# A change to a kernel

A Trainium2 kernel in raw Bass. Each change is traced through the code before it is run; then its result is given, and at the end why.

## The inputs

From the reference program:

~~~python
D_MODEL = 1024
BATCH = 1
SEQ = 256
DEPTH = 1
N_MEM = 256
N_HEADS_A = 8
HEAD_DIM_A = 64
WIDTH_A = N_HEADS_A * HEAD_DIM_A
DILATED_PATTERNS = ((128, 1), (512, 4), (2048, 16))
N_HEADS_B = 8
QK_NOPE_DIM = 64
QK_ROPE_DIM = 32
V_DIM_B = 64
WIDTH_B = N_HEADS_B * V_DIM_B
Q_LORA_RANK = 256
KV_LORA_RANK = 128
ROPE_THETA = 10000.0
MIX_WIDTH = WIDTH_A + WIDTH_B
IN_PROJ_WIDTH = 3 * WIDTH_A + Q_LORA_RANK + KV_LORA_RANK + QK_ROPE_DIM
NUM_BUCKETS = 32
MAX_DISTANCE = 1024
N_HEADS_MEM = 4
HEAD_DIM_MEM = D_MODEL // N_HEADS_MEM
N_EXPERTS = 32
TOP_K = 4
D_EXPERT = D_MODEL
SWIGLU_LIMIT = 7.0
SWIGLU_ALPHA = 1.702
EXPERT_BLOCK = 256
Q_BLOCK = 128
EPS = 1e-6
NEG_INF = -1e30
kernel_name = "hybrid_dilated_mla_moe_encoder"
_drawn_inputs = setup_inputs
def setup_inputs(seed: int = 0) -> dict:
    key = jax.random.key(seed)
    ks = jax.random.split(key, 32)
    f32 = jnp.float32
    L = DEPTH
    def nrm(k, shape, scale):
        return jax.random.normal(k, shape, f32) * scale
    def gain(k, shape):
        return 1.0 + 0.05 * jax.random.normal(k, shape, f32)
    x = nrm(ks[0], (BATCH, SEQ, D_MODEL), 1.0)
    mem = nrm(ks[1], (BATCH, N_MEM, D_MODEL), 1.0)
    positions = (jnp.arange(SEQ, dtype=jnp.int32)[None, :]
                 + jax.random.randint(ks[2], (BATCH, 1), 0, 1024, dtype=jnp.int32))
    return {
        "x": x,
        "mem": mem,
        "positions": positions,
        "g_mix": gain(ks[3], (L, D_MODEL)),
        "w_in": nrm(ks[4], (L, D_MODEL, IN_PROJ_WIDTH), D_MODEL ** -0.5),
        "g_q_a": gain(ks[5], (L, Q_LORA_RANK)),
        "w_q_b": nrm(ks[6], (L, Q_LORA_RANK, N_HEADS_B * (QK_NOPE_DIM + QK_ROPE_DIM)), Q_LORA_RANK ** -0.5),
        "g_kv_a": gain(ks[7], (L, KV_LORA_RANK)),
        "w_kv_b": nrm(ks[8], (L, KV_LORA_RANK, N_HEADS_B * (QK_NOPE_DIM + V_DIM_B)), KV_LORA_RANK ** -0.5),
        "rel_bias": nrm(ks[9], (NUM_BUCKETS, N_HEADS_A), 0.5),
        "g_out_a": gain(ks[10], (L, WIDTH_A)),
        "g_out_b": gain(ks[11], (L, WIDTH_B)),
        "w_o": nrm(ks[12], (L, MIX_WIDTH, D_MODEL), MIX_WIDTH ** -0.5),
        "g_xattn": gain(ks[13], (L, D_MODEL)),
        "g_mem": gain(ks[14], (L, D_MODEL)),
        "w_mq": nrm(ks[15], (L, D_MODEL, D_MODEL), D_MODEL ** -0.5),
        "w_mkv": nrm(ks[16], (L, D_MODEL, 2 * D_MODEL), D_MODEL ** -0.5),
        "w_mo": nrm(ks[17], (L, D_MODEL, D_MODEL), D_MODEL ** -0.5),
        "g_moe": gain(ks[18], (L, D_MODEL)),
        "w_router": nrm(ks[19], (L, D_MODEL, N_EXPERTS), D_MODEL ** -0.5),
        "b_router": nrm(ks[20], (L, N_EXPERTS), 0.01),
        "w_gate_up": nrm(ks[21], (L, N_EXPERTS, D_MODEL, 2 * D_EXPERT), D_MODEL ** -0.5),
        "b_gate_up": nrm(ks[22], (L, N_EXPERTS, 2 * D_EXPERT), 0.02),
        "w_down": nrm(ks[23], (L, N_EXPERTS, D_EXPERT, D_MODEL), D_EXPERT ** -0.5),
        "b_down": nrm(ks[24], (L, N_EXPERTS, D_MODEL), 0.02),
        "g_final": gain(ks[25], (D_MODEL,)),
    }
def setup_inputs(seed=0):
    import zlib
    import numpy as np
    out = dict(_drawn_inputs(seed))
    spreads = {}
    factors = {'g_xattn': 3.959, 'g_mem': 2.746, 'b_gate_up': 6.829, 'b_down': 7.861, 'b_router': 3.597}
    for name, (base, spread) in spreads.items():
        noise = np.random.default_rng([zlib.crc32(name.encode()), seed]).standard_normal(out[name].shape)
        drawn = base * np.exp(spread * noise) if base else spread * noise
        out[name] = __import__('jax').numpy.asarray(drawn.astype(out[name].dtype))
    for name, factor in factors.items():
        out[name] = (out[name] * factor).astype(out[name].dtype)
    return out
~~~

## The kernel

This version passes the check below. Parts that the changes do not touch are left out, as marked.

~~~python
import concourse.bass as bass
from concourse import mybir
from contextlib import ExitStack
import numpy as np
P = 128
D = 1024
SEQ = 256
TT = SEQ // P
KC = D // P
HEADS, DH = 8, 64
WA = HEADS * DH
QL, KVL = 256, 128
ROPE, NOPE = 32, 64
DQB = NOPE + ROPE
ZW = 3 * WA + QL + KVL + ROPE
ZN = ZW // 4
# ... lines 17 to 25 stand in the diff
NCH = NGU + NDN
NSLOT = 12
LEAD = 2
PAIRED = range(7, 27)
QUARTERED = range(NSLOT, NSLOT + NCH + 2)
LAST_UP, LAST_DOWN = (NE - 1) * NCH + NGU - 1, NE * NCH - 1
# ... lines 32 to 36 left out
LIMIT, ALPHA = 7.0, 1.702
# ... lines 38 to 42 left out
C_ID = 0
C_UP = C_ID + P
C_IOTA = C_UP + P
C_EXP = C_IOTA + SEQ
C_STEP = C_EXP + NE
C_FREQ = C_STEP + 1
C_MOD = C_FREQ + ROPE // 2
C_ITEM = C_MOD + NE
C_END = C_ITEM + NITEM
G_MIX, G_X, G_MEM, G_MOE, G_OUT, G_QA, G_KVA = 0, 8, 16, 24, 32, 40, 42
# ... lines 53 to 55 left out
def shape_constants():
# ... lines 57 to 59 left out
    for t in range(TT):
        off = np.arange(SEQ)[None, :] - (t * P + p)[:, None]
# ... lines 62 to 71 left out
def encoder_kernel(nc, x, xT, mem, memT, pos, pos_col, posk, consts, log_counts, w_in, w_q_b, w_kv_b, rel_cur, rel_prev, w_o,
# ... lines 73 to 75 left out
    i32, u32 = mybir.dt.int32, mybir.dt.uint32
# ... lines 77 to 80 left out
    with ctx:
        def sb(name, cols, dt=f32):
            return ctx.enter_context(nc.sbuf_tensor(name, [P, cols], dt))
# ... lines 84 to 86 left out
        cst = sb("cst", C_END)
        gain = work[:, FRONT - G_END:FRONT]
        ones_bf = cst[:, C_UP:C_UP + P // 2].bitcast(bf16)
        up_bf = sb("up_bf", P, bf16)
        stat = sb("stat", 218)
        one = sb("one", 1)
        trig = sb("trig", 6 * 32)
        def region(r, lo, n):
            return ring[:, r * SLOT + lo:r * SLOT + lo + n]
        def col_area(lo, n):
            return work[:, FRONT + 0 + lo:FRONT + 0 + lo + n]
        def pair_area(lo, n):
            return region(11, lo, n)
        def turn_area(lo, n):
            return work[:, FRONT + 2048 + lo:FRONT + 2048 + lo + n]
# ... lines 102 to 105 left out
        def spl(ap, t):
            return ap.rearrange("p (t d) -> p t d", t=t)
# ... lines 108 to 121 left out
        def down_rows(j, f):
            return slot(j + NGU + f // (2 * ROWS))[:, f % (2 * ROWS) * D:(f % (2 * ROWS) + 1) * D]
        def over(ap, shape):
            return ap.to_broadcast(shape)
        ident = cst[:, C_ID:C_ID + P]
        def win(k, lo=0, n=ZW):
# ... lines 128 to 150 left out
        nT_flat = col_area(0, KC * SEQ)
        nT = spl(nT_flat, KC)
        oT = oT_m = nT
        xgT = gate_s = col_area(0, 512)
# ... lines 155 to 161 stand in the diff
        kT96 = spl(pair_area(2048, HEADS * SEQ), HEADS)
        up_s = h_s = extra_area(0, 512)
        bgu = turn_area(0, D).bitcast(bf16)
        bdn = turn_area(0, D)[96:96 + NE, :]
        g_row = region(NE * NCH % NSLOT, 0, D)
        spare = turn_area(0, TT * D)
        qT_a = spl(turn_area(0, 4 * SEQ), 4)
# ... lines 169 to 177 stand in the diff
        NPAIR, NSET = HEADS, 3
        score = [prob_area(i * 1024, 1024).rearrange("p (g t k) -> p g t k", g=2, t=TT) for i in range(NSET)]
        probT = region(6, 0, 2048).rearrange("p (j g m q) -> p j g m q", j=2, g=2, m=TT)
# ... lines 181 to 189 left out
        quad = ctx.enter_context(nc.psum_tensor("quad", [P, 2048], f32))
        bank = [quad[:, 512 * i:512 * (i + 1)] for i in range(4)]
# ... lines 192 to 210 left out
        S = {n: ctx.enter_context(nc.semaphore(n)) for n in names}
# ... lines 212 to 218 left out
        small = turn_area(1988, 47)
# ... lines 220 to 222 left out
        nmax0, esum, ersum, total_f = small[:, 40:42], small[:, 42:44], small[:, 44:46], small[:, 46:47]
        mask_bf = rt[:, 64:64 + NE].bitcast(bf16).rearrange("p (t n) -> p t n", t=TT)
        unset = rt2(96, NE)
# ... lines 226 to 238 stand in the diff
                    for i, n in enumerate(NORMS)}
        nwt = st(112, 4)
        NU = 2 * HEADS * TT
        nmax, den, rden = st(116, NU), st(148, NU), st(180, NU)
        brow = trig[:, 160:192]
        poscol, poscol_i = region(6, 3888, TT), region(6, 3890, TT).bitcast(i32)
# ... lines 245 to 255 left out
        block = ctx.enter_context(nc.Block())
        @block.sync
        def _(sp):
# ... lines 259 to 264 left out
            for k in range(2, KC):
# ... lines 266 to 269 left out
                if k == 3:
                    sp.dma_start(cst[:, :], consts).then_inc(S["ld_cst"], 16)
# ... lines 272 to 283 left out
            def load_chunk(j):
                e, c = divmod(j, NCH)
                src = wgu[c // 2, :, e, :] if c < NGU else wdn[0, :, e, :]
                sp.dma_start(slot(j), src[:, c % 2 * SLOT:(c % 2 + 1) * SLOT]).then_inc(ld_slot[j % NSLOT], 16)
            def load_quarter(j, q, landed):
                e, c = divmod(j, NCH)
                src = wgu[c // 2, :, e, :] if c < NGU else wdn[0, :, e, :]
                lo = c % 2 * SLOT + q * D
                sp.dma_start(slot(j)[:, q * D:(q + 1) * D], src[:, lo:lo + D]).then_inc(landed, 16)
# ... lines 293 to 326 left out
            def refill_in_quarters(j, lasts):
                e, c = divmod(j - NSLOT, NCH)
                for q in range(4):
                    if q < 3:
                        sp.wait_ge(S["parts_used"], lasts[e] * 3 * NCH + (3 * c + q + 1))
# ... lines 332 to 334 left out
            def slot_free(j, lasts):
                e, c = divmod(j - NSLOT, NCH)
                sp.wait_ge(S["chunks_used"], lasts[e] * NCH + (c + 1))
            sp.wait_ge(S["counts_ready"], 1)
            lasts = {0: sp.value_load(last0_i[0:1, :], min_val=0, max_val=NITEM - 1)}
            for e in range(LEAD, NE):
                if e == LEAD + 1:
                    sp.wait_ge(S["ends_ready"], 1)
                if e > LEAD:
                    lasts = {e - LEAD: last_of(e - LEAD)}
                for j in range(e * NCH, (e + 1) * NCH):
                    if pair_first(j):
                        slot_free(j + 1, lasts)
                        src = wgu[j % NCH // 2, :, e, :] if j % NCH < NGU else wdn[0, :, e, :]
                        sp.dma_start(slot_pair(j), src).then_inc(ld_slot[j % NSLOT], 16)
# ... lines 350 to 368 left out
        def _(act):
# ... lines 370 to 394 left out
            act.activation(trig[:, 0:64], trig[:, 64:128], ACT.Sin).then_inc(S["sin_ready"], 1)
            def mem_columns(k):
# ... lines 397 to 400 left out
                act.activation(nT[:, k, :], memT_flat[:, k * SEQ:(k + 1) * SEQ], ACT.Copy,
                               scale=gain[:, G_MEM + k:G_MEM + k + 1]).then_inc(S["mT_ready"], 1)
# ... lines 403 to 406 left out
            for i in range(0, 8, 2):
                act.wait_ge(S["z_mm"], i + 1)
                act.activation(z[:, i // 4, (i % 4) * ZN:(i % 4 + 1) * ZN], bank[i][:, 0:ZN], ACT.Copy,
                               scale=stats_of["x"][3][:, i // 4:i // 4 + 1]).then_inc(S["z_act"], 1)
# ... lines 411 to 421 left out
            def mem_keys(j, b):
                act.wait_ge(S["kT_mm"], j + 1)
                act.activation(kT_mem[:, 2 * j:2 * j + 2, :], spl(bank[b][:, :], 2), ACT.Copy).then_inc(S["kT_ready"], 1)
            def mem_values_out(j, b):
                act.wait_ge(S["v_mm"], j + 1)
                t, n = divmod(j, 2)
                act.activation(v_mem[:, t, n * 512:(n + 1) * 512], bank[b][:, :], ACT.Copy,
                               scale=stats_of["mem"][3][:, t:t + 1]).then_inc(S["v_ready"], 1)
# ... lines 430 to 432 left out
            for j in range(4):
                act.wait_ge(S["qb_mm"], j + 1)
                t, n = divmod(j, 2)
                act.activation(qb[:, t, n * 384:(n + 1) * 384], bank[j][:, 0:384], ACT.Copy,
                               scale=stats_of["z"][3][:, t:t + 1]).then_inc(S["qb_ready"], 1)
            for j in range(2):
                act.wait_ge(S["aT_mm"], j + 1)
                act.activation(qT_a[:, 2 * j:2 * j + 2, :], spl(bank[j][:, :], 2), ACT.Copy,
                               scale=-DH ** -0.5).then_inc(S["qTa_ready"], 1)
# ... lines 442 to 446 left out
            for j in range(4):
                act.wait_ge(S["q96_mm"], j + 1)
                act.activation(qT96[0:DQB, 2 * j:2 * j + 2, :], spl(bank[j][0:DQB, :], 2), ACT.Copy,
                               scale=DQB ** -0.5).then_inc(S["q96_ready"], 1)
            for j in range(4):
                act.wait_ge(S["k96_mm"], j + 1)
                act.activation(kT96[0:DQB, 2 * j:2 * j + 2, :], spl(bank[4 + j][0:DQB, :], 2), ACT.Copy).then_inc(S["k96_ready"], 1)
            def exponentials(c):
# ... lines 455 to 457 left out
                for g in range(2):
                    for t in range(TT):
                        u = 4 * c + 2 * g + t
                        src = score[c % NSET][:, g, t, :] if c < 4 else score_banks[:, c % 2, g, t, :]
                        ins = act.activation(score[c % NSET][:, g, t, :], src, ACT.Exp, bias=nmax[:, u:u + 1],
                                             scale=-1.0 if c < 4 else 1.0, accum_out=den[:, u:u + 1])
                ins.then_inc(S["e_ready"], 1)
            def transposed(c):
# ... lines 466 to 468 left out
                act.activation(probT[:, c % 2, 0, :, :], spl(bank[4][:, :], 2), ACT.Copy).then_inc(S["pT_act"], 1)
            def pair_out(c):
                act.wait_ge(S["pv_mm"], c + 1)
                o = bank[PV_BANKS[c]][:, 0:SEQ]
                act.activation(oT[:, c, :], o, ACT.Copy, scale=gain[:, G_OUT + c:G_OUT + c + 1]).then_inc(S["oT_ready"], 1)
                dst = square_s[:, c % 2, :] if c % 4 else square_sum[:, c // 4, :]
                if c >= 2 and (c - 2) % 4:
                    act.wait_ge(S["oss_pool"], sums_through(c - 2))
                act.activation(dst, o, ACT.Square).then_inc(S["osq_ready"], 1)
# ... lines 478 to 494 left out
            for j in range(4):
                act.wait_ge(S["qm_mm"], j + 1)
                act.activation(qT_m[:, 2 * j:2 * j + 2, :], spl(bank[4 + j][:, :], 2), ACT.Copy,
                               scale=MDH ** -0.5).then_inc(S["qm_ready"], 1)
            def mem_transposed(v):
# ... lines 500 to 502 left out
                act.activation(probT_m[:, v % 2, :, :], spl(bank[2 + v % 2][:, :], 2), ACT.Copy).then_inc(S["pmT_ready"], 1)
            def mem_out(v):
                act.wait_ge(S["om_mm"], v + 1)
                act.activation(oT_m[:, 2 * v:2 * v + 2, :], spl(bank[4 + v % 2][:, :], 2), ACT.Copy).then_inc(S["om_ready"], 1)
            act.wait_ge(S["rs_ready"], SCALES["h"])
            for u in range(MH * TT):
# ... lines 509 to 511 left out
                act.activation(prob_m[:, u % NL, :], bank[(0, 1, 6, 7)[u % 4]][:, 0:SEQ], ACT.Exp, bias=nm8[:, u:u + 1],
                               scale=stats_of["h"][3][:, u % TT:u % TT + 1],
# ... lines 514 to 522 left out
            def half_squared(t, n):
                act.wait_ge(S["h2_ready"], 2 * t + n + 1)
                act.activation(square_late[n], h[:, t, n * 512:(n + 1) * 512], ACT.Square, scale=D ** -0.5,
# ... lines 526 to 528 left out
                act.activation(stats_of["h2"][2][:, t:t + 1], stats_of["h2"][1][:, t:t + 1], ACT.Sqrt).then_inc(S["root_ready"], 1)
            for t in range(TT):
# ... lines 531 to 539 stand in the diff
                               accum_out=esum[:, t:t + 1])
                act.activation(ex[:, t, :], lg[:, t, :], ACT.Exp, bias=nmax0[:, t:t + 1]).then_inc(S["gate_e"], 1)
            act.wait_ge(S["gathered"], 1)
            for i in range(2):
                act.activation(xg_s[:, 256 * i:256 * (i + 1)], bank[2][:, 256 * i:256 * (i + 1)], ACT.Copy).then_inc(S["xg_copied"], 1)
            act.wait_ge(S["gtT_mm"], 1)
# ... lines 546 to 563 stand in the diff
            act.activation(spare[:, 0:512], bank[4][:, :], ACT.Square, scale=D ** -0.5,
                           accum_out=ss[:, 0:1]).then_inc(S["f_sq"], 1)
            act.wait_ge(S["y_done"], 2)
            act.activation(col_area(0, D), y_banks[:, D:2 * D], ACT.Square, scale=D ** -0.5,
# ... lines 568 to 570 left out
            act.activation(h[:, 0, 512:D], bank[5][:, :], ACT.Copy, scale=rs[:, 0:1]).then_inc(S["f_scaled"], 1)
        @block.gpsimd
        def _(pool):
            pool.wait_ge(S["mem_row_out"], 1)
            for j in range(4):
                pool.wait_ge(S["kT_ready"], j + 1)
                pool.tensor_tensor(kT_mem[:, 2 * j:2 * j + 2, :], kT_mem[:, 2 * j:2 * j + 2, :],
                                   over(mem_row.unsqueeze(1), [P, 2, SEQ]), ALU.mult).then_inc(S["kT_scaled"], 1)
            for c in range(NPAIR):
                if c % 4:
# ... lines 581 to 583 left out
                    pool.tensor_tensor(square_sum[:, c // 4, :], square_sum[:, c // 4, :], square_s[:, c % 2, :],
                                       ALU.add).then_inc(S["oss_pool"], 1)
            pool.wait_ge(S["wm_mm"], 5)
            pool.memset(o_s, 0.0).then_inc(S["out_copied"], 1)
            pool.memset(gsel, 0.0).then_inc(S["gsel_ready"], 1)
# ... lines 589 to 592 left out
        def _(dve):
            links = [0]
            def link(ins):
                links[0] += 1
                ins.then_inc(S["vec_chain"], 1)
                dve.wait_ge(S["vec_chain"], links[0])
            def mean_square(of, n, width):
                ss, ms = stats_of[of][0][:, 0:n], stats_of[of][1][:, 0:n]
                dve.tensor_scalar(ms, ss, 1.0 / width, EPS, ALU.mult, ALU.add).then_inc(S["ms_ready"], 1)
# ... lines 602 to 637 left out
            half = ROPE // 2
# ... lines 639 to 641 left out
            magic = 12582912.0
# ... lines 643 to 652 left out
            dve.tensor_scalar(red, red, -1.0, float(np.pi / 2), ALU.mult, ALU.add).then_inc(S["trig_in"], 1)
# ... lines 654 to 682 left out
            dve.tensor_scalar(ms[:, 2:4], ss[:, 2:4], 1.0 / KVL, EPS, ALU.mult, ALU.add).then_inc(S["ms_ready"], 1)
# ... lines 684 to 686 left out
            for j in range(4):
                t, n = divmod(j, 2)
                dve.wait_ge(S["kvb_mm"], j + 1)
                src = bank[4 + j][:, :].rearrange("p (h n) -> p h n", h=4)
# ... lines 691 to 694 left out
                dve.tensor_scalar(vd[:, 4 * n:4 * n + 4, :], src[:, :, NOPE:NOPE + DH], r, None, ALU.mult).then_inc(S["kvb_ready"], 1)
# ... lines 696 to 698 left out
            def rotary():
                dve.wait_ge(S["sin_ready"], 1)
                sin_c, cos_c = trig[:, 0:32], trig[:, 32:64]
                for t in range(TT):
# ... lines 703 to 706 left out
                    for src, nh, base in ((qh, HEADS, NOPE), (kz, 1, 0)):
# ... lines 708 to 718 left out
                        else:
                            full = [P, HEADS, half]
                            dve.tensor_tensor(kd[:, :, NOPE:NOPE + half], over(tm[0], full), over(tm[1], full), ALU.subtract)
                            dve.tensor_tensor(kd[:, :, NOPE + half:DQB], over(tm[2], full), over(tm[3], full),
                                              ALU.add).then_inc(S["ropek_ready"], 1)
                            dve.wait_ge(S["ropek_ready"], t + 1)
            def bias_out(f):
# ... lines 726 to 728 left out
                dve.tensor_reduce(bias[:, t, :, k0:k0 + 16].rearrange("p h k -> p k h"),
                                  bank[f % 4][:, 0:384].rearrange("p (k h s) -> p k h s", k=16, s=3), X,
                                  ALU.add).then_inc(S["bias_ev"], 1)
            def add_counts(hf, t):
                dve.wait_ge(S["bias_ev"], 16 * hf + 8 * t + 8)
                part_of = bias[:, t, :, hf * P:(hf + 1) * P]
                lo = t * SEQ + hf * P
# ... lines 736 to 765 left out
            def normalise(c):
# ... lines 767 to 770 left out
                dve.tensor_tensor(e4, e4, over(r4.unsqueeze(2), [P, 4, SEQ]), ALU.mult).then_inc(S["p_ready"], 1)
# ... lines 772 to 786 left out
            dve.tensor_scalar(stats_of["o"][1], bank[7][:, 0:4], 1.0 / WA, EPS, ALU.mult, ALU.add).then_inc(S["ms_ready"], 1)
# ... lines 788 to 794 left out
            for i, j in enumerate(WO_ORDER):
# ... lines 796 to 805 left out
                dve.scalar_tensor_tensor(hs, bank[WO_BANKS[j]][:, :], rs[:, 2 * t + g:2 * t + g + 1], hs,
                                         ALU.mult, ALU.add).then_inc(S["h_ready"], 1)
# ... lines 808 to 831 left out
            dve.tensor_copy(bgu[64:96, :], bgu_raw[64:96, :]).then_inc(S["bgu_ready"], 1)
            def residual(j):
# ... lines 834 to 836 left out
                dve.tensor_tensor(hs, bank[(0, 1, 6, 7)[j]][:, :], hs, ALU.add).then_inc(S["h2_ready"], 1)
# ... lines 838 to 841 left out
            def token_rs(t):
# ... lines 843 to 845 left out
                dve.scalar_tensor_tensor(ms[:, t:t + 1], ss[:, 2 * t:2 * t + 1], EPS, ss[:, 2 * t + 1:2 * t + 2], ALU.add,
                                         ALU.add).then_inc(S["ms_ready"], 1)
# ... lines 848 to 853 left out
            def top_experts(t):
                dve.wait_ge(S["rt_mm"], t + 1)
                link(dve.scalar_tensor_tensor(lg[:, t, :], bank[t][:, 0:NE], stats_of["h2"][3][:, t:t + 1], brow, ALU.mult,
                                              ALU.add))
                link(dve.max(top[:, t, :], lg[:, t, :]))
                link(dve.max_index(topi[:, t, :], top[:, t, :], lg[:, t, :]))
                link(dve.tensor_tensor(oh[t], over(cst[:, C_EXP:C_EXP + NE].unsqueeze(1), [P, TOPK, NE]),
                                       over(topi[:, t, 0:TOPK].unsqueeze(2), [P, TOPK, NE]), ALU.is_equal))
# ... lines 862 to 880 stand in the diff
            columns(0, 0)
            columns(0, 1)
# ... lines 883 to 887 left out
            token_rs(1)
            top_experts(1)
# ... lines 890 to 901 stand in the diff
            dve.tensor_scalar(first_i, extra[:, 0:1], 1.0, None, ALU.add).then_inc(S["counts_ready"], 1)
            dve.wait_ge(S["gate_e"], 2)
            link(dve.reciprocal(ersum, esum))
            for t in range(TT):
# ... lines 906 to 914 stand in the diff
                dve.tensor_copy(b[:, 0:s], a[:, 0:s])
                link(dve.tensor_tensor(b[:, s:NE], a[:, s:NE], a[:, 0:NE - s], ALU.add))
                a, b = b, a
            ends = a
            dve.tensor_copy(end_i, ends)
            dve.tensor_scalar(last_i, ends, -1.0, None, ALU.add).then_inc(S["ends_ready"], 1)
            item = cst[:, C_ITEM:C_ITEM + NITEM]
            def item_table(lo, n):
                full, it, part = [P, n, NE], item[:, lo:lo + n], ge_ends[:, 0:n, :]
                eid, beg = eid_f[:, lo:lo + n], beg_f[:, lo:lo + n]
                link(dve.tensor_tensor(part, over(it.unsqueeze(2), full), over(ends.unsqueeze(1), full), ALU.is_ge))
                link(dve.tensor_reduce(eid, part, X, ALU.add))
                link(dve.tensor_tensor(part, part, over(ends.unsqueeze(1), full), ALU.mult))
# ... lines 928 to 974 stand in the diff
                                         g_row[:, n * 512:(n + 1) * 512], ALU.mult, ALU.mult).then_inc(S["fin_ready"], 1)
            dve.wait_ge(S["y_done"], 1)
            link(dve.tensor_copy(h[:, 0, 512:D], bank[5][:, :]))
            link(dve.tensor_tensor_reduce(spare[:, 512:D], h[:, 0, 512:D], bank[5][:, :], 1.0 / D, 0.0, ALU.mult, ALU.add,
                                          ss[:, 1:2]))
            dve.wait_ge(S["f_sq"], 1)
            dve.scalar_tensor_tensor(ms[:, 0:1], ss[:, 0:1], EPS, ss[:, 1:2], ALU.add, ALU.add)
            dve.wait_ge(S["f_sq"], 2)
            dve.tensor_scalar(ms[:, 1:2], ss[:, 2:3], EPS, None, ALU.add).then_inc(S["ms_ready"], 1)
# ... lines 984 to 990 left out
        def _(pe):
            mm = pe.matmul
# ... lines 993 to 1321 left out
            mm(bank[3][:, 0:32], up_bf[:, :], mask_bf[:, 0, :], start=True, stop=True)
            pe.wait_ge(S["mask_ready"], 2)
            mm(bank[3][:, 32:64], ones_bf[:, :], mask_bf[:, 0, :], start=True, stop=False)
# ... lines 1325 to 1355 stand in the diff
                if j not in ld_tail:
                    pe.wait_ge(ld_slot[j % NSLOT], 16 * (loads_before(j) + pieces(j)))
# ... lines 1358 to 1417 stand in the diff
                    ins = pe.transpose(bank[3 - i][:, c * P:(c + 1) * P], xg_s[:, c * P:(c + 1) * P], ident)
                ins.then_inc(S["xgT_mm"], 1)
            pe.wait_ge(S["gates_ready"], 2)
            pe.wait_ge(S["xg_ready"], 1)
            for t in range(TT):
# ... lines 1423 to 1429 stand in the diff
                for t in range(TT):
                    for n in range(2):
# ... lines 1432 to 1442 stand in the diff
            for t in range(TT):
                scatter((t,), last=True).then_inc(S["y_done"], 1)
def kernel(x, mem, positions, g_mix, w_in, g_q_a, w_q_b, g_kv_a, w_kv_b, rel_bias, g_out_a, g_out_b, w_o,
# ... lines 1446 to 1449 left out
    def cols(g):
# ... lines 1451 to 1463 left out
    ins = {
        "x": np.asarray(x)[0], "xT": np.concatenate([gains, by_column(np.asarray(x)[0])], axis=1), "mem": np.asarray(mem)[0], "memT": by_column(np.asarray(mem)[0]), "pos": pos, "pos_col": pos.reshape(TT, P).T,
        "posk": np.repeat(pos.reshape(SEQ // 4, 4).T, NB, axis=0),
        "consts": consts, "log_counts": log_counts,
        "w_in": w_in[0], "w_q_b": w_q_b[0], "w_kv_b": w_kv_b[0],
        "rel_cur": np.tile(rel_cur, (P // NB, 1)), "rel_prev": np.tile(rel_prev, (P // NB, 1)),
# ... lines 1470 to 1483 left out
~~~

## The check

Each version is built for the chip and then run in the instruction-level simulator with its race detector on. The run must end, and the outputs must be finite and agree with the reference within bounds. A version can fail by a data race, a semaphore race, a deadlock, NaN or inf, wrong values, a read of memory that it has not written, or a refusal by the build. The simulator fills memory that was never written with NaN and refuses most reads of bytes that still belong to an earlier tile. The race detector takes semaphore waits and drains, with what follows from them, as order. Queue order serves between TensorE's matmuls and transposes, except in the row-tile case below; on another engine it does not order a compute instruction's write after an earlier compute instruction's read, whatever the distance. It also counts as data races, when nothing orders them, two engines on one PSUM bank and 32-partition quadrant, reads included; two matmuls from different row tiles of one tiling mode into one bank and quadrant; and two Pool instructions in which different Q7 cores both read or both write the same 16 partitions, the cores being counted from each operand's start partition. A wait on an engine's compute instruction covers its earlier compute instructions. Most reads of SBUF or PSUM bytes last written under another tensor's name are refused, padding included.

## Change 1, to the kernel above

~~~diff
--- before.py
+++ after.py
@@ -17,9 +17,8 @@
 MH, MDH = 4, 256
 NB = 32
 NE, TOPK = 32, 4
-BLK = 64
-NOVF = SEQ * TOPK // BLK
-NITEM = NE + NOVF
+WIDE, BLK = 64, 32
+NITEM = NE + SEQ * TOPK // BLK
 ROWS = 2
 SLOT = ROWS * 2048
 NGU, NDN = KC // ROWS, KC // (2 * ROWS)
@@ -155,7 +154,7 @@
         hT = sig_s = col_area(512, 512)
         o_s = col_area(1024, 512)
         xg_s = col_area(1536, 512)
-        gtok = col_area(1536, TT * P).rearrange("p (t n s) -> p t n s", t=TT, n=2)
+        gtok = spl(col_area(1536, TT * P), TT)
         ge_ends = col_area(1536, 16 * NE).rearrange("p (i e) -> p i e", e=NE)
         steps = [a.bitcast(bf16).rearrange("p (k q) -> p k q", q=SEQ) for a in (pair_area(0, 4096), region(1, 0, 4096))]
         qT96 = spl(pair_area(0, HEADS * SEQ), HEADS)
@@ -169,9 +168,9 @@
         kT_a = spl(turn_area(1024, 4 * SEQ), 4)
         hT_s = spl(spare, KC)
         rt = extra_area(0, EXTRA)
-        kept = turn_area(D, 292)
-        pick = spl(turn_area(1316, TT * BLK), TT)
-        bsel = turn_area(1444, BLK // 2).bitcast(bf16)
+        kept = turn_area(D, 323)
+        pick = spl(turn_area(1348, TT * WIDE), TT)
+        bsel = turn_area(1476, WIDE // 2).bitcast(bf16)
         gT = turn_area(1476, SEQ)[96:96 + NE, :]
         gsel = turn_area(1732, TT * P)
         NL = 4
@@ -226,13 +225,14 @@
         ex = rt2(160, NE)
         oh = [rt[:, 224 + i * TOPK * NE:224 + (i + 1) * TOPK * NE].rearrange("p (j e) -> p j e", j=TOPK)
               for i in range(TT)]
-        cnt, extra = (rt[:, 224 + 32 * i:224 + 32 * (i + 1)] for i in range(2))
+        extra = rt[:, 256:288]
         eid_f, beg_f = trig[:, 0:NITEM], trig[:, NITEM:2 * NITEM]
-        cum, cum2 = (trig[:, 96 + 32 * i:96 + 32 * (i + 1)] for i in range(2))
+        cum, cum2 = (trig[:, 128 + 32 * i:128 + 32 * (i + 1)] for i in range(2))
+        rows_f = rt[:, 288:304]
         place_e, gates_e = (spl(kept[:, i * TT * NE:(i + 1) * TT * NE], TT) for i in range(2))
-        eid_i, off_i = kept[:, 128:128 + NITEM].bitcast(i32), kept[:, 176:176 + NITEM].bitcast(i32)
-        last_i, end_i = kept[:, 224:224 + NE].bitcast(i32), kept[:, 256:256 + NE].bitcast(i32)
-        first_i, last0_i, items_i = (kept[:, 288 + i:289 + i].bitcast(i32) for i in range(3))
+        eid_i, off_i = kept[:, 128:128 + NITEM].bitcast(i32), kept[:, 192:192 + NITEM].bitcast(i32)
+        last_i, end_i = kept[:, 256:256 + NE].bitcast(i32), kept[:, 288:288 + NE].bitcast(i32)
+        first_i, last0_i, items_i = (kept[:, 320 + i:321 + i].bitcast(i32) for i in range(3))
         def st(lo, n):
             return stat[:, lo:lo + n]
         stats_of = {n: (st(16 * i, 4), st(16 * i + 4, 4), st(16 * i + 8, 4), st(16 * i + 12, 4))
@@ -531,9 +531,9 @@
                 half_squared(t, 0)
                 half_squared(t, 1)
                 token_root(t)
-            def gathered_copy(w):
-                act.wait_ge(S["gathered"], w + 1)
-                act.activation(xg_s, bank[2][:, :], ACT.Copy).then_inc(S["xg_copied"], 1)
+            def gathered_copy(count, rows):
+                act.wait_ge(S["gathered"], count)
+                act.activation(xg_s[0:rows, :], bank[2][0:rows, :], ACT.Copy).then_inc(S["xg_copied"], 1)
             act.wait_ge(S["gate_in"], 1)
             for t in range(TT):
                 act.activation(eg[:, t, :], top[:, t, 0:TOPK], ACT.Exp, bias=nmax0[:, t:t + 1],
@@ -546,18 +546,26 @@
             act.activation(gT, bank[3][0:NE, 0:SEQ], ACT.Copy).then_inc(S["gtT_ready"], 1)
             act.wait_ge(S["counts_ready"], 1)
             items = act.value_load(items_i[0:1, :], min_val=NE, max_val=NITEM - 1)
-            with act.Fori(0, items) as w:
+            def whole_item(w, block, regathered):
+                rows, half = 2 * block, 4 * block
                 act.wait_ge(S["gate_ready"], w + 1)
-                act.activation(sig_s, gate_s, ACT.Sigmoid, scale=ALPHA).then_inc(S["sig_ready"], 1)
-                gathered_copy(w + 1)
+                act.activation(sig_s[0:rows, :], gate_s[0:rows, :], ACT.Sigmoid, scale=ALPHA).then_inc(S["sig_ready"], 1)
+                gathered_copy(w + (2 + regathered), rows)
                 act.wait_ge(S["hid_mm"], w + 1)
                 for i in range(2):
-                    act.activation(hT[:, 256 * i:256 * (i + 1)], bank[2][:, 256 * i:256 * (i + 1)], ACT.Copy).then_inc(S["hid_ready"], 1)
+                    act.activation(hT[:, half * i:half * (i + 1)], bank[2][:, half * i:half * (i + 1)], ACT.Copy).then_inc(S["hid_ready"], 1)
                 act.wait_ge(S["chunks_used"], w * NCH + NCH)
                 act.wait_ge(S["scattered"], w + 1)
                 act.activation(o_s, bank[3][:, :], ACT.Copy).then_inc(S["out_copied"], 1)
                 act.wait_ge(S["gsel_mm"], w + 1)
                 act.activation(gsel, bank[2][:, 0:TT * P], ACT.Copy).then_inc(S["gsel_ready"], 1)
+            act.wait_ge(S["ends_ready"], 1)
+            wide = act.value_load(end_i[0:1, LEAD - 1:LEAD], min_val=LEAD, max_val=NITEM - 1)
+            with act.Fori(0, wide) as w:
+                whole_item(w, WIDE, 0)
+            gathered_copy(wide + 2, 2 * BLK)
+            with act.Fori(wide, items) as w:
+                whole_item(w, BLK, 1)
             fetch_table(4, ACT.Sqrt)
             ss, ms, y0, rs = stats_of["f"]
             act.wait_ge(S["y_done"], 1)
@@ -862,19 +870,19 @@
                 dve.tensor_reduce(mask_bf[:, t, :], oh[t].rearrange("p j e -> p e j"), X, ALU.max).then_inc(S["mask_ready"], 1)
                 dve.wait_ge(S["mask_ready"], t + 1)
                 link(dve.tensor_scalar(unset[:, t, :], mask_bf[:, t, :], BIG, -BIG, ALU.mult, ALU.add))
-            def choose(e, off):
+            def choose(e, off, block):
                 for t in range(TT):
-                    dve.tensor_scalar(pick[:, t, :], cst[:, bass.ds(off + C_IOTA, BLK)], place_e[:, t, bass.ds(e, 1)],
+                    dve.tensor_scalar(pick[:, t, 0:block], cst[:, bass.ds(off + C_IOTA, block)], place_e[:, t, bass.ds(e, 1)],
                                       stats_of["h2"][3][:, t:t + 1], ALU.is_equal, ALU.mult).then_inc(S["pick_ready"], 1)
-            def choose_bias(e):
-                dve.tensor_copy(bsel[0:96, :], over(cst[0:96, bass.ds(e + C_MOD, 1)], [96, BLK])).then_inc(S["bsel_ready"], 1)
-            def columns_out(src, c, n):
+            def choose_bias(e, block):
+                dve.tensor_copy(bsel[0:96, 0:block], over(cst[0:96, bass.ds(e + C_MOD, 1)], [96, block])).then_inc(S["bsel_ready"], 1)
+            def columns_out(src, c, n, block):
                 halves = gain[:, G_MOE:G_MOE + KC].rearrange("p (n c) -> p c n", n=2)[:, c:c + n, :]
-                cols = [a[:, c * P:(c + n) * P].rearrange("p (c n s) -> p c n s", c=n, n=2) for a in (xgT, src)]
-                dve.tensor_tensor(cols[0], cols[1], over(halves.unsqueeze(3), [P, n, 2, BLK]), ALU.mult).then_inc(S["xg_ready"], 1)
-            def gathered_out(w):
-                dve.wait_ge(S["xgT_mm"], w + 2)
-                columns_out(bank[3], 0, 4)
+                cols = [a[:, c * 2 * block:(c + n) * 2 * block].rearrange("p (c n s) -> p c n s", c=n, n=2) for a in (xgT, src)]
+                dve.tensor_tensor(cols[0], cols[1], over(halves.unsqueeze(3), [P, n, 2, block]), ALU.mult).then_inc(S["xg_ready"], 1)
+            def gathered_out(count, block):
+                dve.wait_ge(S["xgT_mm"], count)
+                columns_out(bank[3], 0, 4, block)
             residual(0)
             residual(1)
             residual(2)
@@ -890,12 +898,13 @@
             dve.tensor_scalar(nmax0, top[:, :, 0], -1.0, None, ALU.mult).then_inc(S["gate_in"], 1)
             dve.wait_ge(S["rank_mm"], 1)
             link(dve.tensor_tensor(place_e, spl(bank[3][:, 0:2 * NE], 2), unset, ALU.add))
-            choose(0, 0)
-            link(dve.tensor_copy(cnt, bank[3][:, 64:96]))
-            choose_bias(0)
-            link(dve.tensor_scalar(extra, cnt, float(BLK), None, ALU.is_gt))
-            for m in range(2, SEQ // BLK):
-                link(dve.scalar_tensor_tensor(extra, cnt, float(m * BLK), extra, ALU.is_gt, ALU.add))
+            choose(0, 0, WIDE)
+            choose_bias(0, WIDE)
+            for lo, hi, block in ((0, LEAD, WIDE), (LEAD, NE, BLK)):
+                link(dve.tensor_scalar(extra[:, lo:hi], bank[3][:, 64 + lo:64 + hi], 1.0 / block, -0.5 - 0.5 / block,
+                                       ALU.mult, ALU.add))
+            link(dve.tensor_scalar(extra, extra, magic, None, ALU.add))
+            link(dve.tensor_scalar(extra, extra, -magic, 0.0, ALU.add, ALU.max))
             link(dve.tensor_reduce(total_f, extra, X, ALU.add))
             dve.tensor_scalar(items_i, total_f, float(NE), None, ALU.add)
             dve.tensor_copy(last0_i, extra[:, 0:1])
@@ -906,9 +915,9 @@
                 dve.scalar_tensor_tensor(gates_e[:, t, :], ex[:, t, :], ersum[:, t:t + 1], mask_bf[:, t, :], ALU.mult,
                                          ALU.mult).then_inc(S["gates_ready"], 1)
             dve.wait_ge(S["xgT_mm"], 1)
-            columns_out(bank[3], 0, 2)
+            columns_out(bank[3], 0, 2, WIDE)
             dve.wait_ge(S["xgT_mm"], 2)
-            columns_out(bank[2], 2, 2)
+            columns_out(bank[2], 2, 2, WIDE)
             link(dve.tensor_scalar(cum, extra, 1.0, None, ALU.add))
             a, b = cum, cum2
             for s in (1, 2, 4, 8, 16):
@@ -928,47 +937,64 @@
                 link(dve.tensor_reduce(beg, part, X, ALU.max))
                 dve.tensor_scalar(eid_i[:, lo:lo + n], eid, float(NE - 1), None, ALU.min)
                 link(dve.tensor_tensor(beg, it, beg, ALU.subtract))
-                link(dve.tensor_scalar(off_i[:, lo:lo + n], beg, float(BLK), None, ALU.mult))
-            def place_gates(w):
+                rows = rows_f[:, 0:n]
+                link(dve.tensor_scalar(rows, eid, float(LEAD), 1.0, ALU.is_lt, ALU.add))
+                link(dve.scalar_tensor_tensor(off_i[:, lo:lo + n], beg, float(BLK), rows, ALU.mult, ALU.mult))
+            def place_gates(w, block):
                 e_now = dve.value_load(eid_i[0:1, bass.ds(w, 1)], min_val=0, max_val=NE - 1)
-                off_now = dve.value_load(off_i[0:1, bass.ds(w, 1)], min_val=0, max_val=SEQ - BLK)
+                off_now = dve.value_load(off_i[0:1, bass.ds(w, 1)], min_val=0, max_val=SEQ - block)
+                copies = P // block
                 for t in range(TT):
-                    ins = dve.tensor_scalar(gtok[:, t, :, :], over(cst[:, bass.ds(off_now + C_IOTA, BLK)].unsqueeze(1), [P, 2, BLK]),
+                    ins = dve.tensor_scalar(gtok[:, t, :].rearrange("p (n s) -> p n s", n=copies),
+                                            over(cst[:, bass.ds(off_now + C_IOTA, block)].unsqueeze(1), [P, copies, block]),
                                             place_e[:, t, bass.ds(e_now, 1)], gates_e[:, t, bass.ds(e_now, 1)], ALU.is_equal,
                                             ALU.mult)
                 ins.then_inc(S["gtok_ready"], 1)
-            def choose_next(w):
+            def choose_next(w, block, regathered):
                 nxt = w + 1
                 e_nxt = dve.value_load(eid_i[0:1, bass.ds(nxt, 1)], min_val=0, max_val=NE - 1)
-                off_nxt = dve.value_load(off_i[0:1, bass.ds(nxt, 1)], min_val=0, max_val=SEQ - BLK)
-                dve.wait_ge(S["gathered"], w + 1)
-                choose(e_nxt, off_nxt)
+                off_nxt = dve.value_load(off_i[0:1, bass.ds(nxt, 1)], min_val=0, max_val=SEQ - block)
+                dve.wait_ge(S["gathered"], w + (1 + regathered))
+                choose(e_nxt, off_nxt, block)
                 dve.wait_ge(S["chunks_used"], w * NCH + 1)
-                choose_bias(e_nxt)
-            def activated(w):
+                choose_bias(e_nxt, block)
+            def activated(w, block):
+                n = 2 * block
+                gate_in = bank[0][0:n, :]
+                up_in = bank[1][:, :] if block == WIDE else bank[0][n:2 * n, :]
+                gate, up, sig, hid = gate_s[0:n, :], up_s[0:n, :], sig_s[0:n, :], h_s[0:n, :]
                 dve.wait_ge(S["chunks_used"], w * NCH + NGU)
-                dve.tensor_scalar(gate_s, bank[0][:, :], LIMIT, None, ALU.min).then_inc(S["gate_ready"], 1)
-                dve.tensor_scalar(up_s, bank[1][:, :], LIMIT, -LIMIT, ALU.min, ALU.max).then_inc(S["up_ready"], 1)
+                dve.tensor_scalar(gate, gate_in, LIMIT, None, ALU.min).then_inc(S["gate_ready"], 1)
+                dve.tensor_scalar(up, up_in, LIMIT, -LIMIT, ALU.min, ALU.max).then_inc(S["up_ready"], 1)
                 dve.wait_ge(S["gate_ready"], w + 1)
                 dve.wait_ge(S["up_ready"], w + 1)
-                dve.scalar_tensor_tensor(up_s, up_s, 1.0, gate_s, ALU.add, ALU.mult).then_inc(S["gu_ready"], 1)
+                dve.scalar_tensor_tensor(up, up, 1.0, gate, ALU.add, ALU.mult).then_inc(S["gu_ready"], 1)
                 dve.wait_ge(S["sig_ready"], w + 1)
                 dve.wait_ge(S["gu_ready"], w + 1)
-                dve.tensor_tensor(h_s, up_s, sig_s, ALU.mult).then_inc(S["hmid_ready"], 1)
-            def whole_item(w):
-                choose_next(w)
-                activated(w)
-                gathered_out(w + 1)
-                place_gates(w)
+                dve.tensor_tensor(hid, up, sig, ALU.mult).then_inc(S["hmid_ready"], 1)
+            def whole_item(w, block, regathered):
+                choose_next(w, block, regathered)
+                activated(w, block)
+                gathered_out(w + (3 + regathered), block)
+                place_gates(w, block)
             item_table(0, 4)
             dve.wait_ge(S["counts_ready"], 1)
             items = dve.value_load(items_i[0:1, :], min_val=NE, max_val=NITEM - 1)
-            whole_item(0)
+            dve.wait_ge(S["ends_ready"], 1)
+            wide = dve.value_load(end_i[0:1, LEAD - 1:LEAD], min_val=LEAD, max_val=NITEM - 1)
+            whole_item(0, WIDE, 0)
             dve.wait_ge(S["gsel_mm"], 1)
-            for lo, n in ((4, 12), (16, 16), (32, 16)):
+            for lo, n in ((4, 12), (16, 16), (32, 16), (48, 16)):
                 item_table(lo, n)
-            with dve.Fori(1, items) as w:
-                whole_item(w)
+            with dve.Fori(1, wide) as w:
+                whole_item(w, WIDE, 0)
+            dve.wait_ge(S["gathered"], wide + 1)
+            choose(LEAD, 0, BLK)
+            dve.wait_ge(S["chunks_used"], wide * NCH)
+            choose_bias(LEAD, BLK)
+            gathered_out(wide + 3, BLK)
+            with dve.Fori(wide, items) as w:
+                whole_item(w, BLK, 1)
             ss, ms, y0, rs = stats_of["f"]
             def out_scaled(t, n):
                 dve.scalar_tensor_tensor(h[:, t, n * 512:(n + 1) * 512], bank[4 + 2 * t + n][:, :], rs[:, t:t + 1],
@@ -1325,31 +1351,39 @@
             mm(bank[3][:, 32:64], up_bf[:, :], mask_bf[:, 1, :], start=False, stop=True)
             mm(bank[3][:, 64:96], ones_bf[:, :], mask_bf[:, 0, :], start=True, stop=False)
             mm(bank[3][:, 64:96], ones_bf[:, :], mask_bf[:, 1, :], start=False, stop=True).then_inc(S["rank_mm"], 1)
-            def gather(first=False):
+            def turned(dst, src):
+                rows = src.shape[0]
+                if rows == P:
+                    return pe.transpose(dst, src, ident)
+                return mm(dst, src, ident[0:rows, 0:rows], start=True, stop=True)
+            def gather(block, first=False):
                 for t in range(TT):
                     if first:
                         pe.wait_ge(S["pick_ready"], t + 1)
                     for n in range(2):
-                        ins = mm(bank[2][n * BLK:(n + 1) * BLK, :], pick[:, t, :], h[:, t, n * 512:(n + 1) * 512],
+                        ins = mm(bank[2][n * block:(n + 1) * block, :], pick[:, t, 0:block], h[:, t, n * 512:(n + 1) * 512],
                                  start=(t == 0), stop=(t == TT - 1))
                 ins.then_inc(S["gathered"], 1)
-            def gathered_columns(w):
-                pe.wait_ge(S["xg_copied"], w + 2)
+            def gathered_columns(count, block):
+                n = 2 * block
+                pe.wait_ge(S["xg_copied"], count)
                 for c in range(4):
-                    ins = pe.transpose(bank[3][:, c * P:(c + 1) * P], xg_s[:, c * P:(c + 1) * P], ident)
+                    ins = turned(bank[3][:, c * n:(c + 1) * n], xg_s[0:n, c * P:(c + 1) * P])
                 ins.then_inc(S["xgT_mm"], 1)
             def scatter(tiles=range(TT), last=False):
                 for t in tiles:
                     for n in range(2):
-                        lo = n * BLK
-                        ins = mm(bank[4 + 2 * t + n][:, :], gsel[lo:lo + BLK, t * P:(t + 1) * P], o_s[lo:lo + BLK, :],
+                        lo = n * (P // 2)
+                        ins = mm(bank[4 + 2 * t + n][:, :], gsel[lo:lo + P // 2, t * P:(t + 1) * P], o_s[lo:lo + P // 2, :],
                                  start=False, stop=last, skip_group_check=True)
                 return ins
-            def biases(w):
-                pe.wait_ge(S["bsel_ready"], w + 1)
+            def hidden_rows(n, block):
+                b, lo = divmod(n * block, P)
+                return bank[b][lo:lo + block, :]
+            def biases(count, block):
+                pe.wait_ge(S["bsel_ready"], count)
                 for n in range(4):
-                    lo = n % 2 * BLK
-                    mm(bank[n // 2][lo:lo + BLK, :], bsel[0:96, :], bgu[0:96, n * 512:(n + 1) * 512], start=True, stop=False)
+                    mm(hidden_rows(n, block), bsel[0:96, 0:block], bgu[0:96, n * 512:(n + 1) * 512], start=True, stop=False)
             def chunk_in(j):
                 if pair_second(j):
                     j -= 1
@@ -1358,60 +1392,63 @@
             def quarter_in(j, q):
                 if j in ld_tail:
                     pe.wait_ge(ld_tail[j][q], 32)
-            def item(w, j):
-                pe.wait_ge(S["xg_ready"], w + 1)
+            def item(w, j, block, regathered):
+                pe.wait_ge(S["xg_ready"], w + (1 + 2 * regathered))
                 for k in range(KC):
-                    if k == 2:
+                    if k == 2 and not regathered:
                         pe.wait_ge(S["xg_ready"], w + 2)
                     if k % ROWS == 0:
                         chunk_in(j + k // ROWS)
                     for n in range(4):
                         if n % 2 == 0:
                             quarter_in(j + k // ROWS, k % ROWS * 2 + n // 2)
-                        lo = n % 2 * BLK
-                        ins = mm(bank[n // 2][lo:lo + BLK, :], xgT[:, k % 4 * P + k // 4 * BLK:k % 4 * P + k // 4 * BLK + BLK],
+                        lo = (k % 4 * 2 + k // 4) * block
+                        ins = mm(hidden_rows(n, block), xgT[:, lo:lo + block],
                                  up_rows(j, k)[:, n * 512:(n + 1) * 512], start=False, stop=(k == KC - 1))
                         if j < LEAD * NCH and n % 2 and 2 * (k % ROWS) + n // 2 < 3:
                             ins.then_inc(S["parts_used"], 1)
                     if k % ROWS == ROWS - 1:
                         ins.then_inc(S["chunks_used"], 1)
                 pe.wait_ge(S["gsel_ready"], w + 1)
-                pe.wait_ge(S["pick_ready"], w * TT + 2 * TT)
-                gather()
+                pe.wait_ge(S["pick_ready"], w * TT + (2 + regathered) * TT)
+                gather(block)
                 pe.wait_ge(S["out_copied"], w + 1)
                 scatter().then_inc(S["scattered"], 1)
-                gathered_columns(w + 1)
+                gathered_columns(w + (3 + regathered), block)
                 pe.wait_ge(S["hmid_ready"], w + 1)
+                rows = 2 * block
                 for c in range(4):
-                    ins = pe.transpose(bank[2][:, c * P:(c + 1) * P], h_s[:, c * P:(c + 1) * P], ident)
+                    ins = turned(bank[2][:, c * rows:(c + 1) * rows], h_s[0:rows, c * P:(c + 1) * P])
                 ins.then_inc(S["hid_mm"], 1)
-                biases(w + 1)
-                pe.wait_ge(S["xg_ready"], w + 3)
+                biases(w + (2 + regathered), block)
+                pe.wait_ge(S["xg_ready"], w + (3 + regathered))
                 for f in range(KC):
                     if f in (0, 2):
                         pe.wait_ge(S["hid_ready"], w * 2 + (f // 2 + 1))
                     if f % (2 * ROWS) == 0:
                         chunk_in(j + NGU + f // (2 * ROWS))
                     quarter_in(j + NGU + f // (2 * ROWS), f % (2 * ROWS))
-                    lhs = hT[:, f % 4 * P + f // 4 * BLK:f % 4 * P + f // 4 * BLK + BLK]
+                    lhs = hT[:, (f % 4 * 2 + f // 4) * block:(f % 4 * 2 + f // 4 + 1) * block]
+                    sums = P // 2 // block
                     for n in range(2):
-                        ins = mm(bank[3][n * BLK:(n + 1) * BLK, :], lhs,
-                                 down_rows(j, f)[:, n * 512:(n + 1) * 512], start=(f == 0), stop=(f == KC - 1))
+                        lo = n * (P // 2) + f % sums * block
+                        ins = mm(bank[3][lo:lo + block, :], lhs,
+                                 down_rows(j, f)[:, n * 512:(n + 1) * 512], start=(f < sums), stop=(f >= KC - sums))
                     if j < LEAD * NCH and f % (2 * ROWS) < 2 * ROWS - 1:
                         ins.then_inc(S["parts_used"], 1)
                     if f % (2 * ROWS) == 2 * ROWS - 1:
                         ins.then_inc(S["chunks_used"], 1)
                 pe.wait_ge(S["gtok_ready"], w + 1)
                 for t in range(TT):
-                    ins = pe.transpose(bank[2][:, t * P:(t + 1) * P], gtok[:, t, :, :].rearrange("p n s -> p (n s)"), ident)
+                    ins = pe.transpose(bank[2][:, t * P:(t + 1) * P], gtok[:, t, :], ident)
                 ins.then_inc(S["gsel_mm"], 1)
             def end_of(e):
                 return pe.value_load(end_i[0:1, e:e + 1], min_val=1, max_val=NITEM - 1)
             residual_in(1, 1)
-            gather(first=True)
+            gather(WIDE, first=True)
             pe.wait_ge(S["counts_ready"], 1)
             first = pe.value_load(first_i[0:1, :], min_val=1, max_val=NITEM - 1)
-            biases(0)
+            biases(1, WIDE)
             for i in range(2):
                 pe.wait_ge(S["xg_copied"], i + 1)
                 for c in range(2 * i, 2 * i + 2):
@@ -1423,7 +1460,7 @@
                 ins = pe.transpose(bank[3][0:NE, t * P:(t + 1) * P], gates_e[:, t, :], ident)
             ins.then_inc(S["gtT_mm"], 1)
             with pe.Fori(0, first) as w:
-                item(w, 0)
+                item(w, 0, WIDE, 0)
             def down_biases():
                 pe.wait_ge(S["gtT_ready"], 1)
                 pe.wait_ge(S["ld_late"], 64)
@@ -1432,11 +1469,22 @@
                         ins = mm(bank[4 + 2 * t + n][:, :], gT[:, t * P:(t + 1) * P], bdn[:, n * 512:(n + 1) * 512],
                                  start=False, stop=False, skip_group_check=True)
             pe.wait_ge(S["ends_ready"], 1)
-            for e in range(1, NE):
+            for e in range(1, LEAD):
+                with pe.Fori(end_of(e - 1), end_of(e)) as w:
+                    item(w, e * NCH, WIDE, 0)
+            for n in range(4):
+                mm(hidden_rows(n, WIDE), up_bf[0:96, 0:WIDE], bgu[0:96, n * 512:(n + 1) * 512], start=False, stop=True)
+            wide = end_of(LEAD - 1)
+            pe.wait_ge(S["gsel_ready"], wide + 1)
+            pe.wait_ge(S["pick_ready"], wide * TT + 2 * TT)
+            gather(BLK)
+            biases(wide + 2, BLK)
+            gathered_columns(wide + 3, BLK)
+            for e in range(LEAD, NE):
                 if e == NE // 2:
                     down_biases()
                 with pe.Fori(end_of(e - 1), end_of(e)) as w:
-                    item(w, e * NCH)
+                    item(w, e * NCH, BLK, 1)
             items = end_of(NE - 1)
             pe.wait_ge(S["out_copied"], items + 1)
             pe.wait_ge(S["gsel_ready"], items + 1)
~~~

### Trace

1. Hunks in order.
 - Constants: WIDE 64, BLK 32, so NITEM = 32 + 1024/32 = 64.
 - `gtok` becomes a flat [P, 2, 128].
 - `kept` has 323 columns; `pick` moves to 1348 and `bsel` to 1476.
 - `cnt` is gone; `extra` is rt 256:288 and `rows_f` rt 288:304. `cum`/`cum2` move to trig 128/160; the integer tables widen.
 - ACT: `gathered_copy(count, rows)`, `whole_item`, and two loops split at `wide` with one extra copy between.
 - DVE: `choose`, `choose_bias`, `columns_out` and `gathered_out` take a block; extra is computed by rounding; the item table gains a factor; two loops with a regather between.
 - PE: `turned`, `hidden_rows`, split down sums, a closing matmul, a regather, two kinds of item.

2. Do the new places collide? `kept` spans 1024..1346, and its tables are 128:192, 192:256, 256:288, 288:320 and 320..322. `pick` spans 1348..1475 (2*64). `bsel` is 32 fp32 columns, 1476..1507. `gT` holds 1476..1731 but only `[96:96 + NE, :]`, while `bsel` is written and read as `[0:96, ...]`, so the partitions are disjoint. `hT_s` also covers these columns, as it did for the old positions. Its readers, PE's `mem_queries` matmuls, come before `rt_mm`, which DVE passes in `top_experts` before any `choose`.

3. trig has 192 columns: eid 0:64, beg 64:128, cum 128:160, cum2 160:192. cum2 lands on `brow = trig[:, 160:192]`. Is brow still needed? Its printed reader is `link(dve.scalar_tensor_tensor(lg[:, t, :], ..., brow, ...))` in `top_experts`. Both calls are linked and precede the prefix sum. With five steps, `ends` ends up as cum2, disjoint from eid and beg. The collision is harmless.

4. Rounding in `extra`. Block 64: count 64 gives 0.492 → 0, 65 gives 0.508 → 1. Block 32: 32 gives 0.484 → 0, 33 gives 0.516 → 1. Count 0 gives -0.508 → -1, and max makes it 0. `magic` is set earlier in the same function. `extra` lies over oh[0], whose reduction was waited by `mask_ready`. Total extra is at most the sum of (cnt-1)/32, below 32, so items ≤ 63 = NITEM-1.

5. DVE now reads counts straight from bank 3. Can PE write bank 3 meanwhile? Its next writes there are the first transposes, after `pe.wait_ge(S["counts_ready"], 1)`. That increment follows the linked reads, so the order holds.

6. Item table: the pieces 4+12+16+16+16 make 64. off = beg*32*rows, with rows 2 for eid < 2. For w = items, eid clamps to 31 and beg = 0. Largest offsets are 3*64 = 192 and 7*32 = 224, within SEQ - block. `ge_ends` lies on xg_s/gtok. The late tables follow `gsel_mm` 1, and ACT's next xg_s write needs gathered 3, for which PE needs pick_ready 6, which DVE issues after the tables since wide ≥ 2.

7. Semaphores, wide part. Start: gathered 1, xg_copied 2, xgT_mm 2, xg_ready 2, pick_ready 2, bsel_ready 1. Item 0: pick_ready 4, gathered 2, ACT waits 0+2, xg_copied 3, PE waits 3, xgT_mm 3, DVE waits 3, xg_ready 3, biases waits 2. After `wide` items: gathered W+1, xg_copied W+2, xgT_mm W+2, xg_ready W+2, pick_ready 2W+2, bsel_ready W+1.

8. Transition. DVE waits gathered W+1, so the discarded pick has been read, then `choose` gives pick_ready 2W+4. PE waits `wide * TT + 2 * TT` = 2W+4. `choose_bias` follows chunks_used W*NCH, which comes after the last bias matmul read bsel; bsel_ready W+2 meets `biases(wide + 2, BLK)`. gather gives gathered W+2, ACT copies, xg_copied W+3, PE `gathered_columns(wide + 3, BLK)`, xgT_mm W+3, `gathered_out(wide + 3, BLK)`, xg_ready W+3. No circle: DVE's waits there concern PE work that is already issued or depends on DVE's earlier `choose`.

9. Narrow items at w = W: xg_ready W+3 is met; choose_next waits gathered W+2 (met) and raises pick_ready to 2W+6, as PE asks. gathered W+3 is ACT's count, xg_copied W+4, xgT_mm W+4, xg_ready W+4, biases at W+3. A middle w adds one to each, pick_ready two. At w = items-1 the prefetch completes and nothing waits beyond it.

10. PSUM at the transition. Bank 2: PE waits gsel_ready W+1, so ACT's gsel copy is over. Bank 3: the o_s copy precedes that gsel copy on ACT, and DVE's last gathered_out read was covered by xg_ready W+2 inside the item. Bank 0/1: DVE's reads precede hmid_ready, which PE waited for. The closing matmul adds finite `up_bf` times `bgu` with stop=True into all four open groups. Then start=True in bank 0 rewrites each 32-row quadrant, and bank 1 is used no more.

11. Narrow up projection: rows n*32 in bank 0, one quadrant each, so the Trainium skill's PSUM page (clearing per bank and quadrant) keeps the four groups independent. All have K of 96 or 128 from partition 0, so no second row tile appears. DVE takes gate from rows 0..63 and up from 64..127; the up output starts at partition 0. One PSUM input per instruction is legal; the later two-input operations both start at partition 0.

12. Are transposed layouts consistent? `turned` with 64 rows computes src.T @ identity, [128, 64]. A [64, 128] stationary and a [64, 64] moving operand are legal. In the narrow items and the regather, row tile 0 is the only 64-row tile writing bank 3; scatter's tile at 64 writes banks 5 and 7.

13. Down sums at block 32: lo = n*64 + f%2*32, starts at f = 0,1 and stops at 6,7, each in its own quadrant. All 128 rows of o_s are written. gtok repeats the 32 gates four times, so each 64-row scatter adds the even and odd partial sums of one half. The product is complete.

14. SBUF aliases in narrow items: xg_s is overwritten by gtok only after xgT_mm W+4, and by ACT only after gathered, which follows PE's gtok transposes. gate_s over xgT is written after chunks_used w*NCH+NGU. h_s rows 64..127 are stale but unread.

15. ACT now waits ends_ready before item 0. DVE needs for it gate_e 2 and xgT_mm 2, fed by ACT's earlier copies; gtT_mm precedes it as well. No cycle appears. The consts generator for the widened C_ITEM is left out, as is the whole SBUF total; growth is 64 bytes per partition.

16. No fault found. The riskiest new access is the regather, overwriting pick, bsel, xg_s and bank 2 after a discarded prefetch. It is closed by `dve.wait_ge(S["gathered"], wide + 1)`, `dve.wait_ge(S["chunks_used"], wide * NCH)` and `pe.wait_ge(S["gsel_ready"], wide + 1)`. The forecast is a pass; the remaining risk is a builder rule or space not visible here.

Verdict before the run: it passes the check (chance of passing: 84 in 100).

### Result

The version passed the check. It also gave the right result on a Trainium2 chip.

## Why change 1 passed

A near version failed with a data race:

~~~text
PsumBankConflict: PSUM bank conflict (core 0): Activation READ(quad) and the earlier PE WRITE(quad) both use PSUM bank 2, partitions 0-31, and nothing orders them: the earlier instruction is PE instruction #891 and engine Activation is only synchronized with PE instructions through #884.
Prior Instruction I-3799 :  PE Matmult out=[dt.float32@quad_set+1024:[[2048, 32], [1, 512]]] in=[dt.float32@h_set+1024:[[2048, 128], [1, 512]], dt.float32@work_set+3524:[[4672, 128], [1, 32]]] start_tensor_calc=False stop_tensor_calc=True tile_size=(128, 32) tile_position=(0, 0) 
[cut]
~~~

From that version to this one:

~~~diff
--- before.py
+++ after.py
@@ -1476,4 +1476,5 @@
                 mm(hidden_rows(n, WIDE), up_bf[0:96, 0:WIDE], bgu[0:96, n * 512:(n + 1) * 512], start=False, stop=True)
             wide = end_of(LEAD - 1)
+            pe.wait_ge(S["gsel_ready"], wide + 1)
             pe.wait_ge(S["pick_ready"], wide * TT + 2 * TT)
             gather(BLK)
~~~

The likeliest break is the new gather between the two loops. It writes bank 2, where the last wide item's gate transposes lie until Activation copies them with `act.activation(gsel, bank[2][:, 0:TT * P], ACT.Copy)`.

Inside `item`, `pe.wait_ge(S["gsel_ready"], w + 1)` stands before `gather(block)`. The gather outside needs its own wait. The initial memset plus W copies bring `gsel_ready` to W+1, which `pe.wait_ge(S["gsel_ready"], wide + 1)` asks for.

The near version lacks only that line. Its `pick_ready` wait follows DVE work released by `gathered`, and says nothing of Activation's last copy. The message names PE #891, writing 32 partitions by 512 columns of bank 2 from 32 weight columns: this fits `gather(BLK)` with t = 1, n = 0. Activation is ordered only through #884. The Activation read is not named; it is likely the gsel copy, since the xg copy waits for `gathered`.

The deciding rule is the check's: two engines on one bank and quadrant must be ordered, reads included. The PSUM page of the Trainium skill describes such collisions as hardware errors. The next bank 2 reader, `gathered_copy(wide + 2, 2 * BLK)`, waits for this gather.

The trace in hindsight. The forecast was right. Step 10 decided it: bank 2 is closed by `gsel_ready` W+1, the very line the near version lacks, and step 16 names it among the closing lines. The counts of steps 4, 7, 8 and 9 recount correctly. The constants generator and the whole SBUF total, which step 15 set aside as left out, are settled by the pass, as is the legality of the up operand in step 11, read from partition 64 and written from 0.

To carry over. When a loop is split and one of its steps is repeated between the halves, check that every wait guarding that step inside the loop is repeated too or covered by another wait, with the count that the repeated step needs, above all for a PSUM bank that another engine still reads.
